# Hybrid layer: mLSTM, stick-breaking attention, memory attention, gated output projection

A Trainium2 kernel in raw Bass, and a series of changes to it. Each change is traced through the code, then its result is given.

The kernel normalizes the input and the memory, transposes them on pe, and keeps activations and weights as high and low F32R parts, so that each projection is three matmul passes of eight steps into one PSUM bank. act and dve empty the banks and count `pj_free`, pe counts `pj_done`, and pool or dve makes the low parts of the weights. Two trips over `hp` run the stick-breaking attention heads. They are followed by a convolution, memory attention, a chunked mLSTM recurrence and the output projection with its norm and residual. All buffers lie at fixed addresses and many share bytes over time. Only explicit semaphore waits order the engines, and `after(reg, k)` adds the offset `CR` to the counts that `start` raises at the beginning.

## The inputs

The reference program's inputs, by name, type and shape:

~~~text
x: float32 [1, 1024, 1024]
mem: float32 [1, 256, 1024]
g_pre: float32 [1024]
w_in: float32 [1024, 4104]
conv_w: float32 [4, 1024]
conv_b: float32 [1024]
i_bias: float32 [4]
f_bias: float32 [4]
g_mlstm_head: float32 [512]
g_sb_head: float32 [256]
g_mem_head: float32 [256]
g_mem: float32 [1024]
w_mem_kv: float32 [1024, 512]
w_out: float32 [1024, 1024]
g_post: float32 [1024]
~~~

## The kernel

This version passes the check below. Parts that the changes do not touch are left out, as marked.

~~~python
from contextlib import ExitStack
import concourse.bass as bass
from concourse import mybir
ALU = mybir.AluOpType
ACT = mybir.ActivationFunctionType
AX_X = mybir.AxisListType.X
F32 = mybir.dt.float32
F32R = mybir.dt.float32r
BF16 = mybir.dt.bfloat16
P = 128
S = 1024
D = 1024
KT = D // P
NT = S // P
HALF = 512
NM = 256
H = 4
DH = 128
DA = 64
CW = 4
VW = DH + 1
EPS = 1e-6
NEG = -1e30
C_QM, C_KM, C_VM, C_OM, C_ZM, C_IF = 0, 512, 1024, 1536, 2048, 2560
C_QS, C_KS, C_VS, C_ZS, C_QC, C_ZC = 2568, 2824, 3080, 3336, 3592, 3848
PT_CW, PT_CB, PT_GPRE, PT_GMEM, PT_GM, PT_GS, PT_GC, N_PT = 0, 32, 40, 48, 56, 60, 62, 64
T_KS, T_VS, T_ZS, T_SB, T_CONV, T_VM, T_OUT, T_END = 4, 8, 10, 12, 24, 32, 36, 44
G_KS, G_VS, G_ZS, G_SB, G_CONV, G_VM, G_END = 4, 12, 20, 24, 48, 64, 80
CR = 4
PARTS = 4
ROUNDS = NT // 2
def after(reg, k):
    return reg + (k + 1 + CR)
# ... lines 34 to 51 left out
def hybrid_layer(nc, x, mem, g_pre, w_in, conv_w, conv_b, i_bias, f_bias, g_mlstm_head, g_sb_head,
# ... lines 53 to 58 left out
    NSEG = len(seg_index)
    assert NSEG % 2 == 0
    with ExitStack() as ctx:
        def sem(name):
            return ctx.enter_context(nc.semaphore(name))
        at = {"next": -(-nc.sbuf_base // 64) * 64}
        size = {F32: 4, F32R: 4, BF16: 2}
        def region(nbytes):
            base = at["next"]
            at["next"] = base + -(-nbytes // 64) * 64
            assert at["next"] <= nc.sbuf_top
            return {"at": base, "end": at["next"]}
        def place(reg, name, shape, dt=F32):
            n = size[dt]
            for d in shape[1:]:
                n *= d
            t = nc.alloc_sbuf_tensor_at(name, shape, dt, offset=reg["at"])
            reg["at"] += -(-n // 64) * 64
            assert reg["at"] <= reg["end"], name
            return t
        def again(reg, back):
            return {"at": back, "end": reg["end"]}
        r_ht = region(2 * KT * S * 4)
# ... lines 82 to 93 left out
        xr = place(again(r_yg, b_yg), "xr", [P, NT, D])
        qkm = place(r_qk, "qkm", [P, KT, S])
        q = again(r_qk, b_qk)
        mt_hi = place(q, "mt_hi", [P, KT, NM], F32R)
        mt_lo = place(q, "mt_lo", [P, KT, NM], F32R)
        q = again(r_qk, b_qk)
        qk_s = place(q, "qk_s", [P, 4 * S])
        v_s = place(q, "v_s", [P, NT, H * DA])
        row_iw = place(q, "row_iw", [H, NT, P])
        row_e = place(q, "row_e", [H, NT, P])
        q = again(r_qk, b_qk)
        xt = place(q, "xt", [P, 2, D])
        ot = place(q, "ot", [P, 2, D])
        gpost = place(q, "gpost", [P, D])
        sq_out = place(q, "sq_out", [P, D])
        vm = place(r_vm, "vm", [P, NT * H * VW])
# ... lines 110 to 129 left out
        os_ = place(r_os, "os", [P, NT, H, DA])
        q = again(r_wk, b_wk)
        at_ = place(q, "at", [P, 2, HALF])
        ts = place(q, "ts", [P, 2, HALF])
        sq_in = place(again(r_wk, b_wk + 4096), "sq_in", [P, D])
        sq_odd_out = place(again(r_wk, b_wk + 8192), "sq_odd_out", [P, D])
        qz = place(q, "qz", [P, 2, 2, P])
        q = again(r_wk, b_wk)
        pc = place(q, "pc", [P, H, NM])
        pct = place(q, "pct", [P, 2 * HALF])
        sqc = place(q, "sqc", [P, 2 * H, DA])
        hnc = place(q, "hnc", [P, 2 * H, DA])
        qcz = place(q, "qcz", [P, H, P])
# ... lines 143 to 194 left out
        ps = ctx.enter_context(nc.psum_tensor("ps", [P, 8 * HALF], F32))
        def bank(b, n=HALF, off=0, parts=P):
            return ps[0:parts, b * HALF + off:b * HALF + off + n]
# ... lines 198 to 202 left out
        w_hi, w_lo = sem("w_hi"), sem("w_lo")
        gw_hi, gw_lo = sem("gw_hi"), sem("gw_lo")
        c_ready = sem("c_ready")
        pt_done, pt_ready = sem("pt_done"), sem("pt_ready")
        rs_ready = sem("rs_ready")
        xn_ready = sem("xn_ready")
        sq_odd = sem("sq_odd")
        tr_done = sem("tr_done")
        hi_done, lo_done = sem("hi_done"), sem("lo_done")
        pj_done = sem("pj_done")
        pj_free = [sem("pj_free0"), sem("pj_free1")]
        gt_ready = sem("gt_ready")
        rt_done = sem("rt_done")
# ... lines 216 to 256 left out
        def start(eng, name):
            for s_ in starts_at_cr[name]:
                eng.sem_inc(s_, CR)
        class Chain:
            def __init__(self, eng, s):
                self.eng, self.s, self.n, self.it, self.per, self.base = eng, s, 0, None, 0, 0
            def __call__(self, ins):
                ins.then_inc(self.s, 1)
                self.n += 1
                self.eng.wait_ge(self.s, self.n if self.it is None else self.it * self.per + self.n)
            def loop(self, it, per, first=0):
                self.n -= first * per
                self.it, self.per, self.base = it, per, self.n
            def end(self, end):
                assert self.n - self.base == self.per
                self.n, self.it = self.base + self.per * end, None
# ... lines 273 to 279 left out
            def raw(n, slot, src):
                sp.wait_ge(w_hi, n - 1)
                sp.wait_ge(w_lo, n - 1)
                sp.dma_start(wraw[:, :, P * slot:P * slot + P], src).then_inc(s_raw[slot], 16)
# ... lines 284 to 348 left out
            def residual_in(it, a):
                sp.wait_ge(ot_ready, after(it * 2, a - 2))
                sp.dma_start(xt[:, a, :], x[0][bass.ds(it * 256 + a * P, P), :]).then_inc(s_xt[a], 16)
            def result_out(it, a):
                sp.wait_ge(ot_ready, after(it * 2, a))
                sp.dma_start(out[0][bass.ds(it * 256 + a * P, P), :], ot[:, a, :]).then_inc(s_out[a], 16)
# ... lines 355 to 369 left out
        def _(pool):
# ... lines 371 to 389 left out
            pool.affine_select(out=maskd[:, :], in_=maskd[:, :], compare_op=ALU.is_ge, fill=NEG, base=0,
                               pattern=[[1, P]], channel_multiplier=-1).then_inc(c_ready, 1)
            def low(n, slot, dst=None, col=None):
                pool.wait_ge(w_hi, n + 1)
                raw = wraw[:, :, P * slot:P * slot + P]
                if dst is None:
                    hi, lo = whi[:, :, P * slot:P * slot + P], wlo[:, :, P * slot:P * slot + P]
                else:
                    hi, lo = ht_hi[:, :, col], ht_lo[:, :, col]
                pool.tensor_tensor(lo, raw, hi.bitcast(F32), ALU.subtract).then_inc(w_lo, 1)
            def low_by_dve(n, count):
                pool.wait_ge(w_lo, n)
                pool.wait_ge(dve_low, count)
                pool.sem_inc(w_lo, 1)
# ... lines 404 to 406 left out
            pool.tensor_tensor(wlo[:, :, 256:264], wraw[:, :, 256:264], whi[:, :, 256:264].bitcast(F32),
                               ALU.subtract).then_inc(gw_lo, 1)
            low(T_VS, 0)
            low_by_dve(T_VS + 1, 1)
            for n in range(T_ZS, T_SB):
                low(n, n % 2)
            pool.wait_ge(lo_done, 24)
            for half in range(2):
                pool.wait_ge(pj_free[half], G_VS // 2)
            with pool.Fori(0, 2) as hp:
                for what, j, part in order:
                    if what == "scores" and j % 2 == 0:
                        i = j // 2
                        pool.wait_ge(z_ready, after(hp * 16, 2 * i - 3))
                        pool.tensor_tensor(qz[:, i % 2, :, :],
                                           qk_s[:, bass.ds(hp * S + i * P, P)].unsqueeze(1).broadcast_to([P, 2, P]),
                                           own[:, :].unsqueeze(2).broadcast_to([P, 2, P]), ALU.mult).then_inc(q_staged, 1)
                    if what == "proj" and j % 2 == 1 and part == PARTS - 1:
                        low(T_SB + hp * 6 + j // 2, (j // 2) % 2)
            with pool.Fori(0, 4) as it:
                for a in range(2):
                    low(T_CONV + it * 2 + a, a)
            pool.wait_ge(pj_free[0], G_CONV // 2)
            pool.wait_ge(pj_free[1], G_CONV // 2)
            pool.wait_ge(av_done, after(0, 2 * NSEG - 1))
            pool.memset(r8[:, :], 1.0)
# ... lines 433 to 447 left out
            def stage(c0, a):
# ... lines 449 to 451 left out
                pool.tensor_tensor(kst[:, b, :, :], qkm[:, H:2 * H, tok],
                                   ones[:, :, :].broadcast_to([P, H, P]), ALU.mult).then_inc(k_staged, 1)
                pool.wait_ge(s_nm[b], c0 * 8 + 16 * (a // 2 + 1))
                pool.tensor_tensor(dm[:, b, :, :], dm[:, b, :, :],
                                   maskd[:, :].unsqueeze(1).broadcast_to([P, H, P]), ALU.add).then_inc(nm_masked, 1)
                pool.wait_ge(s_iw[b], c0 * 8 + 16 * (a // 2 + 1))
                pool.wait_ge(n_done, after(c0, a - 2))
                pool.tensor_tensor(qs2[:, b, :, :], qkm[:, 0:H, tok], iwb[:, b, :, :], ALU.mult).then_inc(q_scaled, 1)
            def low_out(c0, a):
                low(T_OUT + c0 + a, a % 2, True, bass.ds(c0 * P + a * P, P))
# ... lines 462 to 469 left out
            def residual(it, a, first=0):
                pool.wait_ge(on_ready, after(it * 2, a))
                pool.wait_ge(s_xt[a], it * 16 + 16)
                pool.tensor_tensor(ot[:, a, first:D], ot[:, a, first:D], xt[:, a, first:D], ALU.add).then_inc(ot_ready, 1)
# ... lines 474 to 479 left out
        def _(pe):
            LOW = 2 * KT
            WEIGHTS_STAY = [(0, i, k) for k in range(KT) for i in range(2)] + [(1, 0, k) for k in range(KT)]
            WEIGHTS_MOVE = [(i, 0, k) for k in range(KT) for i in range(2)] + [(0, 1, k) for k in range(KT)]
            def product(dst, stat, move, passes, lo, first=0, end=3 * KT, before=None):
                for n in range(first, end):
                    i, j, k = passes[n]
                    if n == LOW and lo is not None:
                        pe.wait_ge(w_lo, lo)
                    if before is not None and n % 2 == 0 and n < LOW:
                        before(k)
                    last = pe.matmul(dst, stat(i, k), move(j, k), start=(n == 0), stop=(n == 3 * KT - 1))
                return last
            start(pe, "pe")
            htp, wp, mtp = (ht_hi, ht_lo), (whi, wlo), (mt_hi, mt_lo)
            def feature_group(slot, half, lo, part=None, b=None, before=None):
                size = 3 * KT // PARTS
                first, end = (0, 3 * KT) if part is None else (size * part, size * (part + 1))
                return product(bank(half if b is None else b), lambda i, k: wp[i][:, k, P * slot:P * slot + P],
                               lambda j, k: htp[j][:, k, half * HALF:half * HALF + HALF],
                               WEIGHTS_STAY, lo, first, end, before)
            def token_group(tt, b, n, lo, src=htp):
                return product(bank(b, n), lambda i, k: src[i][:, k, P * tt:P * tt + P],
                               lambda j, k: wp[j][:, k, 0:n], WEIGHTS_MOVE, lo)
            pe.wait_ge(c_ready, 1)
            pe.wait_ge(s_par, 16 * 9)
            pe.transpose(bank(7, N_PT), prow[:, :], ident[0:N_PT, 0:N_PT]).then_inc(pt_done, 1)
            def turn_group(n, tiles, src, k):
                if n == 5:
                    pe.wait_ge(pt_ready, 1)
                if n >= 6:
                    pe.wait_ge(lo_done, n - 5)
                b = 2 + n % 6
                for i, t in enumerate(tiles):
                    last = pe.transpose(bank(b, P, P * i), src[:, t, P * k:P * k + P], ident[:, :])
                last.then_inc(tr_done, 1)
            pe.wait_ge(xn_ready, 2)
            for k in range(KT):
                turn_group(k, (0, 1), mraw, k)
            for n in range(2):
                pe.wait_ge(w_hi, n + 1)
                product(bank(n, NM), lambda i, k: wp[i][:, k, P * n:P * n + P], lambda j, k: mtp[j][:, k, :],
                        WEIGHTS_STAY, n + 1, before=None if n else (lambda k: pe.wait_ge(lo_done, k + 1))
                        ).then_inc(pj_done, 1)
            def turn_half(h2, first=0, end=KT):
                for k in range(first, end):
                    turn_group(8 + 8 * h2 + k, range(4 * h2, 4 * h2 + 4), xr, k)
            pe.wait_ge(xn_ready, 6)
            turn_half(0)
            pe.wait_ge(w_hi, 4)
            for n in range(2):
                pe.wait_ge(pj_free[n], 1)
                token_group(n, n, NM, 4, mtp).then_inc(pj_done, 1)
            pe.wait_ge(xn_ready, 10)
            turn_half(1, 0, 6)
            for g in range(4):
                half, a = g // 2, g % 2
                if half == 0:
                    pe.wait_ge(w_hi, T_KS + a + 1)
                pe.wait_ge(pj_free[a], G_KS // 2 + half)
                feature_group(a, half, T_KS + a + 1 if half == 0 else None, b=a,
                              before=(lambda k: pe.wait_ge(lo_done, 8 + 8 * half + k + 1)) if a == 0 else None
                              ).then_inc(pj_done, 1)
                if g == 0:
                    turn_half(1, 6, KT)
            for a in range(2):
                pe.wait_ge(w_hi, T_KS + 2 + a + 1)
                for half in range(2):
                    pe.wait_ge(pj_free[half], G_KS // 2 + 2 + a)
                    feature_group(a, half, T_KS + 2 + a + 1).then_inc(pj_done, 1)
            pe.wait_ge(w_hi, T_ZS)
            pe.wait_ge(gw_lo, 1)
            for tt in range(NT):
                pe.wait_ge(pj_free[tt % 2], G_VS // 2 + tt // 2)
                token_group(tt, tt % 2, 264, T_ZS).then_inc(pj_done, 1)
            pe.wait_ge(gt_ready, NT)
            for g in range(2):
                for tt in range(NT):
                    last = pe.transpose(bank(2 + 2 * g + tt // 4, P, P * (tt % 4), H),
                                        gt[:, tt, H * g:H * g + H], ident[:, :])
            last.then_inc(rt_done, 1)
            def turn_rows():
                pe.wait_ge(row_dve, 15)
                for r, row in enumerate((row_a, row_d, row_b)):
                    for c in range(NT):
                        last = pe.transpose(bank(6, H, (r * NT + c) * H), row[:, c, :], ident[0:H, 0:H])
                last.then_inc(ct_done, 1)
            for a in range(2):
                pe.wait_ge(w_hi, T_ZS + a + 1)
                for half in range(2):
                    pe.wait_ge(pj_free[half], G_ZS // 2 + a)
                    for part in range(PARTS):
                        if a == half == 1 and part == PARTS - 1:
                            turn_rows()
                        last = feature_group(a, half, T_ZS + a + 1, part)
                    last.then_inc(pj_done, 1)
            pe.wait_ge(ct_free, 1)
            with pe.Fori(0, 2) as hp:
                for what, j, part in order:
                    if what == "proj":
                        tile, half = j // 2, j % 2
                        if part == 0:
                            if half == 0:
                                pe.wait_ge(w_hi, hp * 6 + (T_SB + tile + 1))
                            pe.wait_ge(pj_free[half], hp * 6 + (G_SB // 2 + tile))
                        last = feature_group(tile % 2, half, hp * 6 + (T_SB + tile + 1), part)
                        if part == PARTS - 1:
                            last.then_inc(pj_done, 1)
                        continue
                    i, hh = j // 2, j % 2
                    if what == "scores":
                        n = P * (i + 1)
                        pe.wait_ge(q_staged, after(hp * 8, i))
                        pe.wait_ge(sg_ready, after(hp * 16, j - 2))
                        for lo in range(0, n, HALF):
                            w = min(HALF, n - lo)
                            pe.matmul(bank(2 + 2 * hh + lo // HALF, w), qz[:, i % 2, hh, :],
                                      qk_s[:, bass.ds(hp * S + (2 * S + lo), w)], start=True, stop=(lo + w < n))
                        pe.matmul(bank(2 + 2 * hh + i // 4, P, P * (i % 4)), identb[:, :], maskb[:, :],
                                  start=False, stop=True).then_inc(z_ready, 1)
                    elif what == "turn":
                        g = seg_index[(j, part)]
                        pe.wait_ge(a_ready, after(hp * 16, j))
                        pe.wait_ge(t_ev, after(hp * NSEG, g - 1))
# ... lines 604 to 616 left out
            with pe.Fori(0, 4) as it:
                for a in range(2):
                    pe.wait_ge(w_hi, it * 2 + (T_CONV + a + 1))
                    for half in range(2):
                        pe.wait_ge(pj_free[half], it * 2 + (G_CONV // 2 + a))
                        feature_group(a, half, it * 2 + (T_CONV + a + 1)).then_inc(pj_done, 1)
            def v_group(n):
                if n % NT == 0:
                    pe.wait_ge(w_hi, T_VM + 2 * (n // NT) + 2)
                pe.wait_ge(pj_free[n % 2], G_VM // 2 + n // 2)
                token_group(n % NT, n % 2, 256, T_VM + 2 * (n // NT) + 2).then_inc(pj_done, 1)
            def turn_out(b):
                pe.wait_ge(hn_ready, after(0, b))
# ... lines 630 to 704 left out
            def chunk_round(c0, first=False, final=False):
                m_outputs(c0, 0)
                m_scores(c0, 1)
                if not first:
                    m_turn(c0, -1)
                m_outputs(c0, 1)
                if not final:
                    m_scores(c0, 2)
                m_turn(c0, 0)
# ... lines 714 to 722 left out
            def output(reg, a, half):
                y = (y_first[0][:, :, :], y_first[1][:, :, :]) if a == 0 else (whi[:, :, P:2 * P], wlo[:, :, P:2 * P])
                return product(bank(2 * a + half), lambda i, k: y[i][:, k, :],
                               lambda j, k: htp[j][:, k, HALF * half:HALF * half + HALF], WEIGHTS_MOVE,
                               T_OUT + 4 * half + 4 if isinstance(reg, int) and reg == 0 else None)
# ... lines 728 to 744 left out
        def _(act):
            start(act, "act")
            chain = Chain(act, self_act)
            def func(dst, src, f, **kw):
                return act.activation(dst, src, f, **kw)
            act.preload_act_table_set("natural_log_exp_and_others")
            act.wait_ge(c_ready, 1)
            def high(n, slot, half_n, freed, col=None):
                act.wait_ge(s_raw[slot], half_n * 16 + 16)
                act.wait_ge(pj_done, freed)
                dst = whi[:, :, P * slot:P * slot + P] if col is None else ht_hi[:, :, col]
                func(dst, wraw[:, :, P * slot:P * slot + P], ACT.Copy).then_inc(w_hi, 1)
# ... lines 757 to 766 left out
            def split_high(n, dst, width, g):
                act.wait_ge(tr_done, n + 1)
                func(dst, bank(2 + n % 6, width), ACT.Copy, scale=g).then_inc(hi_done, 1)
            act.wait_ge(pt_ready, 1)
            for k in range(KT):
                split_high(k, mt_hi[:, k, :], NM, pt[:, PT_GMEM + k:PT_GMEM + k + 1])
                if k % 4 == 3:
                    n = k // 4
                    act.wait_ge(s_raw[n], 16)
                    func(whi[:, :, P * n:P * n + P], wraw[:, :, P * n:P * n + P], ACT.Copy).then_inc(w_hi, 1)
            def x_rms(i):
                act.wait_ge(s_x[i], 16)
                chain(func(sq_in[:, :], xr[:, 2 * i, :], ACT.Square, accum_out=ssx[:, 2 * i:2 * i + 1]))
                act.wait_ge(sq_odd, i + 1)
                chain(func(ssx[:, 2 * i:2 * i + 2], ssx[:, 2 * i:2 * i + 2], ACT.Ln, bias=epsc[:, :], scale=1.0 / D))
                func(rsx[:, 2 * i:2 * i + 2], ssx[:, 2 * i:2 * i + 2], ACT.Exp, scale=-0.5).then_inc(rs_ready, 1)
            def x_high(h2, ks_=range(KT)):
                for k in ks_:
                    split_high(8 + 8 * h2 + k, ht_hi[:, k, HALF * h2:HALF * h2 + HALF], HALF,
                               pt[:, PT_GPRE + k:PT_GPRE + k + 1])
# ... lines 787 to 794 left out
            high(4, 0, 2, 4)
            high(5, 1, 2, 4)
            act.wait_ge(s_gw, 16)
            func(whi[:, :, 256:264], wraw[:, :, 256:264], ACT.Copy).then_inc(gw_hi, 1)
            def sb_copy(g, tile, half, b):
                act.wait_ge(pj_done, g + 1)
                func(qk_s[:, tile * S + half * HALF:tile * S + half * HALF + HALF], bank(b), ACT.Copy
                     ).then_inc(pj_free[b], 1)
            x_high(1, range(0, 6))
            sb_copy(G_KS, 0, 0, 0)
            x_high(1, range(6, KT))
            sb_copy(G_KS + 1, 1, 0, 1)
            sb_copy(G_KS + 2, 0, 1, 0)
            high(T_KS + 2, 0, T_KS // 2 + 1, G_KS + 3)
# ... lines 809 to 817 left out
            flat = lambda r: r[:, :, :].rearrange("h c t -> h (c t)")
            func(flat(row_a), ps[0:H, 2 * HALF:4 * HALF], ACT.Identity, bias=ifb[:, 0:1]).then_inc(row_act, 1)
            func(flat(row_m), ps[0:H, 4 * HALF:6 * HALF], ACT.Identity, bias=ifb[:, 1:2]).then_inc(row_act, 1)
            def raw_gate(n):
                a, half = n // 2, n % 2
                act.wait_ge(pj_done, G_ZS + n + 1)
                func(yg[:, 4 + a, HALF * half:HALF * half + HALF], bank(half), ACT.Copy).then_inc(pj_free[half], 1)
            raw_gate(0)
            act.wait_ge(row_dve, 1)
            func(flat(row_b), flat(row_b), ACT.Exp, scale=-1.0).then_inc(row_act, 1)
            act.wait_ge(row_act, 3)
            func(flat(row_b), flat(row_b), ACT.Ln, bias=onec[0:H, :]).then_inc(row_act, 1)
            raw_gate(1)
            high(T_SB, 0, T_SB // 2, G_ZS + 2)
# ... lines 832 to 845 left out
            with act.Fori(0, 2) as hp:
                for what, j, part in order:
                    if what == "scores":
# ... lines 849 to 854 left out
                        z = ps[:, (2 + 2 * hh) * HALF:(2 + 2 * hh) * HALF + n]
                        func(keep[:, hh, 0:n], z, ACT.Sigmoid, scale=-(DA ** -0.5)).then_inc(kp_ready, 1)
                        func(beta[:, hh, 0:n], z, ACT.Sigmoid, scale=DA ** -0.5).then_inc(sg_ready, 1)
                    if what == "proj" and part == PARTS - 1:
                        tile, half = j // 2, j % 2
                        act.wait_ge(pj_done, hp * 12 + (G_SB + j + 1))
                        tok = slice(HALF * half, HALF * half + HALF)
                        ygf = yg[:, :, :].rearrange("p m t -> p (m t)")
                        if tile < 2:
                            func(ygf[:, bass.ds(hp * (2 * S) + (tile * S + half * HALF), HALF)], bank(half), ACT.Sigmoid
                                 ).then_inc(pj_free[half], 1)
                        elif tile < 4:
                            act.wait_ge(ts_free, after(hp * 4, j - 4 - 2))
# ... lines 868 to 873 left out
            for n in range(4):
                a, half = n // 2, n % 2
                act.wait_ge(pj_free[half], G_ZS // 2 + a + 1)
                if n < 2:
                    act.wait_ge(ts_free, after(0, 2 * 4 - 1))
                else:
                    act.wait_ge(zs_gate, n - 1)
                func(ts[:, n % 2, :], yg[:, 4 + a, HALF * half:HALF * half + HALF], ACT.Sigmoid).then_inc(zs_sig, 1)
            act.wait_ge(s_rows[1], 16)
            act.wait_ge(cb_zero, 1)
            with act.Fori(0, 4) as it:
                for a in range(2):
                    m = it * 2 + a
                    for half in range(2):
                        act.wait_ge(pj_done, it * 4 + (G_CONV + 2 * a + half + 1))
                        act.wait_ge(cv_sum, after(it * 2, a - 2))
                        func(cb[:, a, 3 + HALF * half:3 + HALF * half + HALF], bank(half), ACT.Copy
                             ).then_inc(pj_free[half], 1)
                    high(None, a, it + (T_CONV // 2 + 1), it * 4 + (G_CONV + 2 * a + 2))
                    for half in range(2):
                        act.wait_ge(pj_free[half], it * 2 + (G_CONV // 2 + a + 1))
                    qk = qkm[:, :, :].rearrange("p m t -> p (m t)")[:, bass.ds(m * S, S)]
                    func(qk, cb[:, a, 3:3 + S], ACT.Identity, bias=pt[:, bass.ds(m + PT_CB, 1)],
# ... lines 897 to 902 left out
            def probabilities(b):
                act.wait_ge(mx_ready, after(0, b))
                act.wait_ge(pt2_done, after(0, b - 1))
                for h in range(H):
                    c = func(pc[:, h, :], bank(2 + h // 2, NM, NM * (h % 2)), ACT.Exp, bias=nmx[:, h:h + 1],
                             scale=DA ** -0.5, accum_out=sums[:, h:h + 1])
                c.then_inc(p_ready, 1)
            def v_copy(n):
                u, tt = n // NT, n % NT
                act.wait_ge(pj_done, G_VM + n + 1)
                func(vm4[:, tt, 2 * u:2 * u + 2, 0:DH],
                     bank(n % 2, 2 * DH).rearrange("p (a e) -> p a e", a=2), ACT.Copy).then_inc(pj_free[n % 2], 1)
            def decays(c0, a):
                b = a % 2
                act.wait_ge(nm_masked, after(c0, a))
                for h in range(H):
                    c = func(dm[:, b, h, :], dm[:, b, h, :], ACT.Exp, bias=col(c0, 0, a, h))
                c.then_inc(d_ready, 1)
            def col(c0, r, a, h):
                return cols[:, :, :].rearrange("p r n -> p (r n)")[:, bass.ds(c0 * H + (r * NT * H + a * H + h), 1)]
            probabilities(0)
            act.wait_ge(cv_out, after(0, 7))
            for b in range(NT):
                v_copy(2 * b)
                act.wait_ge(pt2_done, after(0, b))
                act.wait_ge(oc_done, after(0, b - 1))
                func(pct[:, HALF:2 * HALF], bank(5), ACT.Copy).then_inc(pa_ev, 1)
                if b < NT - 1:
                    v_copy(2 * b + 1)
                if b == NT // 2 - 1:
                    for a in range(2):
                        high(None, a, 1 + T_VM // 2, G_VM + NT)
                if b < NT - 1:
                    probabilities(b + 1)
                act.wait_ge(ssc_ready, after(0, b - 1))
                func(sqc[:, 0:H, :].rearrange("p h e -> p (h e)"), os_[:, b, :, :].rearrange("p h e -> p (h e)"),
                     ACT.Square)
                act.wait_ge(oc_done, after(0, b))
                func(sqc[:, H:2 * H, :].rearrange("p h e -> p (h e)"), bank(6, H * DA), ACT.Square
                     ).then_inc(sqc_ready, 1)
                if b == NT - 1:
                    decays(0, 0)
                act.wait_ge(ssc_ready, after(0, b))
                chain(func(l8[:, :], u8[:, :], ACT.Ln, bias=epsc[:, :], scale=1.0 / DA))
                func(l8[:, :], l8[:, :], ACT.Exp, scale=-0.5).then_inc(rsc_ready, 1)
            def weighted_keys(c0, a):
                b = a % 2
                act.wait_ge(kt_done, after(c0, a))
                act.wait_ge(kv_done, after(c0, a - 2))
                for h in range(H):
                    c = func(kw[:, b, h, :], bank(1, P, P * h), ACT.Copy, scale=col(c0, 1, a, h))
                c.then_inc(kw_ready, 1)
# ... lines 955 to 963 left out
            def head_rms(c0, a):
                act.wait_ge(ssm_ready, after(c0, a))
                chain(func(l4[:, :], u4[:, :], ACT.Ln, bias=epsc[:, :], scale=1.0 / DH))
                func(l4[:, :], l4[:, :], ACT.Exp, scale=-0.5).then_inc(rsm_ready, 1)
            def chunk_round(c0, half_tile, final=False):
                for a in range(2):
                    more = not (final and a == 1)
                    if more:
                        decays(c0, a + 1)
                    numerators(c0, a)
                    if more:
                        weighted_keys(c0, a + 1)
                    high(None, a, half_tile, G_END, bass.ds(c0 * P + a * P, P))
                    head_rms(c0, a)
            v_copy(2 * NT - 1)
            weighted_keys(0, 0)
            chunk_round(0, T_OUT // 2)
            with act.Fori(1, ROUNDS - 1) as it:
                chain.loop(it, 2, 1)
                chunk_round(it * 2, it + T_OUT // 2)
            chain.end(ROUNDS - 1)
            def y_high(reg, a):
                act.wait_ge(yo_done, after(reg * 2, a - 2))
                func(y_first[0][:, :, :] if a == 0 else whi[:, :, P:2 * P], yg[:, :, bass.ds(reg * 256 + a * P, P)],
                     ACT.Copy).then_inc(y_hi, 1)
            y_high(0, 0)
            chunk_round(NT - 2, ROUNDS - 1 + T_OUT // 2, final=True)
            act.wait_ge(ygm_done, after(0, NT - 1))
            def out_rms(it, a):
                act.wait_ge(yo_done, after(it * 2, a))
                chain(func(sq_out[:, :], ps[:, 2 * a * HALF:(2 * a + 2) * HALF], ACT.Square, accum_out=sso[:, a:a + 1]))
                chain(func(sso[:, a:a + 1], sso[:, a:a + 1], ACT.Ln, bias=epsc[:, :], scale=1.0 / D))
                act.wait_ge(on_ready, after(it * 2, a - 2))
                func(rso[:, a:a + 1], sso[:, a:a + 1], ACT.Exp, scale=-0.5).then_inc(rso_ready, 1)
            y_high(0, 1)
            act.wait_ge(s_gp, 16)
# ... lines 1000 to 1015 left out
        def _(dve):
# ... lines 1017 to 1025 left out
            def scale(i, src, t, at0):
                dve.wait_ge(rs_ready, i + 1)
                for k in range(2):
                    dve.tensor_scalar(src[:, t + k, :], src[:, t + k, :], rsx[:, at0 + k:at0 + k + 1], None,
                                      ALU.mult).then_inc(xn_ready, 1)
            def x_low(h2):
                for k in range(KT):
# ... lines 1033 to 1035 left out
                    dve.scalar_tensor_tensor(out=ht_lo[:, k, tok], in0=bank(2 + n % 6),
                                             scalar=pt[:, PT_GPRE + k:PT_GPRE + k + 1],
                                             in1=ht_hi[:, k, tok].bitcast(F32), op0=ALU.mult, op1=ALU.subtract
                                             ).then_inc(lo_done, 1)
            scale(0, mraw, 0, 8)
            dve.wait_ge(pt_ready, 1)
            for k in range(KT):
                dve.wait_ge(hi_done, k + 1)
                dve.scalar_tensor_tensor(out=mt_lo[:, k, :], in0=bank(2 + k % 6, NM),
                                         scalar=pt[:, PT_GMEM + k:PT_GMEM + k + 1],
                                         in1=mt_hi[:, k, :].bitcast(F32), op0=ALU.mult, op1=ALU.subtract
                                         ).then_inc(lo_done, 1)
            squares(0)
            squares(1)
            scale(1, xr, 0, 0)
            scale(2, xr, 2, 2)
            for n in range(2):
                dve.wait_ge(pj_done, n + 1)
                dve.tensor_copy(k_c[:, n, :], bank(n, NM)).then_inc(pj_free[n], 1)
            x_low(0)
            squares(2)
# ... lines 1057 to 1059 left out
            for n in range(2):
                dve.wait_ge(pj_done, n + 3)
                dve.tensor_copy(v_c[:, n, :], bank(n, NM)).then_inc(pj_free[n], 1)
            x_low(1)
            def low(n):
                dve.wait_ge(w_hi, n + 1)
                dve.tensor_tensor(wlo[:, :, P:2 * P], wraw[:, :, P:2 * P], whi[:, :, P:2 * P].bitcast(F32),
                                  ALU.subtract).then_inc(dve_low, 1)
            low(T_VS + 1)
            for tt in range(NT):
                dve.wait_ge(pj_done, G_VS + tt + 1)
                dve.tensor_copy(gt[:, tt, :], bank(tt % 2, 8, 256)).then_inc(gt_ready, 1)
                dve.tensor_copy(v_s[:, tt, :], bank(tt % 2, 256)).then_inc(pj_free[tt % 2], 1)
            step = Chain(dve, row_dve)
            flat = lambda r: r[:, :, :].rearrange("h c t -> h (c t)")
            dve.wait_ge(row_act, 2)
            step(dve.scalar_tensor_tensor(out=flat(row_b), in0=flat(row_m), scalar=-1.0, in1=flat(row_m),
                                          op0=ALU.mult, op1=ALU.max))
            step(dve.memset(flat(row_d), 1.0))
            step(dve.memset(row_d[:, :, 0:1], 0.0))
            step(dve.memset(flat(row_e), 0.0))
            dve.wait_ge(row_act, 4)
            step(dve.scalar_tensor_tensor(out=flat(row_m), in0=flat(row_m), scalar=0.0, in1=flat(row_b),
                                          op0=ALU.min, op1=ALU.subtract))
            step(dve.tensor_tensor_scan(flat(row_b), flat(row_d), flat(row_m), 0.0, ALU.mult, ALU.add))
            step(dve.tensor_tensor(flat(row_a), flat(row_a), flat(row_b), ALU.subtract))
            step(dve.tensor_copy(bl_[:, :], row_b[:, :, P - 1]))
            step(dve.tensor_copy(row_e[:, 1:NT, 0], bl_[:, 0:NT - 1]))
            step(dve.tensor_tensor_scan(flat(row_m), flat(row_e), flat(row_a), 0.0, ALU.add, ALU.max))
            step(dve.tensor_copy(ml[:, :], row_m[:, :, P - 1]))
            step(dve.memset(mp[:, 0:1], 0.0))
            step(dve.tensor_tensor(mp[:, 1:NT], bl_[:, 0:NT - 1], ml[:, 0:NT - 1], ALU.add))
            step(dve.tensor_tensor(row_d[:, :, :], row_a[:, :, :], ml[:, :].unsqueeze(2).broadcast_to([H, NT, P]),
                                   ALU.subtract))
            step(dve.scalar_tensor_tensor(out=flat(row_b), in0=flat(row_b), scalar=-1.0, in1=flat(row_m),
                                          op0=ALU.mult, op1=ALU.subtract))
            step(dve.tensor_tensor(row_iw[:, :, :], mp[:, :].unsqueeze(2).broadcast_to([H, NT, P]), row_m[:, :, :],
                                   ALU.subtract))
            step(dve.tensor_scalar(flat(row_m), flat(row_m), -1.0, None, ALU.mult))
            with dve.Fori(0, 2) as hp:
                chain.loop(hp, 16 + 4)
                ygf = yg[:, :, :].rearrange("p m t -> p (m t)")
                def shares(j):
                    hh, n = j % 2, P * (j // 2 + 1)
                    dve.wait_ge(kp_ready, after(hp * 16, j))
                    chain(dve.tensor_tensor_scan(keep[:, hh, n - 1::-1], keep[:, hh, n - 1::-1], keep[:, hh, n - 1::-1],
# ... lines 1106 to 1109 left out
                def gates(j):
# ... lines 1111 to 1120 left out
                    elif tile == 4:
                        dve.wait_ge(gs_ready, after(hp * 6, j - 4))
                        y = ygf[:, bass.ds(hp * S + (6 * S + half * HALF), HALF)]
                        dve.scalar_tensor_tensor(out=y, in0=bank(half), scalar=pt[:, bass.ds(hp + PT_GC, 1)], in1=y,
                                                 op0=ALU.mult, op1=ALU.mult).then_inc(pj_free[half], 1)
                    elif tile == 5:
                        dve.wait_ge(pj_done, hp * 12 + (G_SB + j + 1))
                        dve.tensor_copy(q_c[:, :, :].rearrange("p m t -> p (m t)")[
                            :, bass.ds(hp * S + half * HALF, HALF)], bank(half)).then_inc(pj_free[half], 1)
# ... lines 1130 to 1165 left out
            def maximum(b):
                dve.wait_ge(sc_done, after(0, b))
                chain(dve.tensor_reduce(mx[:, :], ps[:, 2 * HALF:4 * HALF].rearrange("p (h m) -> p h m", h=H),
                                        AX_X, ALU.max))
                dve.tensor_scalar(nmx[:, :], mx[:, :], -(DA ** -0.5), None, ALU.mult).then_inc(mx_ready, 1)
# ... lines 1171 to 1193 left out
            def gate(b):
                dve.wait_ge(yt_done, after(0, b))
                y = yg[:, 4:8, P * b:P * b + P]
                dve.tensor_tensor(y, y, bank(7).rearrange("p (m t) -> p m t", m=4), ALU.mult).then_inc(y_done, 1)
# ... lines 1198 to 1231 left out
            def denominators(c0, a):
                dve.wait_ge(ns_ready, after(c0, a))
                chain(dve.scalar_tensor_tensor(out=den[:, :], in0=ns[:, a, :, DH], scalar=-1.0, in1=ns[:, a, :, DH],
                                               op0=ALU.mult, op1=ALU.max))
                chain(dve.tensor_tensor(den[:, :], den[:, :], cols[:, 2, bass.ds(c0 * H + a * H, H)], ALU.max))
                chain(dve.reciprocal(r4[:, :], den[:, :]))
# ... lines 1238 to 1245 left out
            def mean_squares(c0, a):
                dve.wait_ge(sqm_ready, after(c0, a))
                chain(dve.tensor_reduce(ss4[:, :], sqm[:, :, :], AX_X, ALU.add))
                chain(dve.tensor_tensor(ss4[:, :], ss4[:, :], r4[:, :], ALU.mult))
                dve.tensor_tensor(u4[:, :], ss4[:, :], r4[:, :], ALU.mult).then_inc(ssm_ready, 1)
            def normed(c0, a):
                dve.wait_ge(rsm_ready, after(c0, a))
                chain(dve.tensor_tensor(cf4[:, :], l4[:, :], r4[:, :], ALU.mult))
                dve.wait_ge(ym_done, after(c0, a - 2))
                dve.tensor_tensor(hnm[:, a, :, :], ns[:, a, :, 0:DH], cf4[:, :].unsqueeze(2).broadcast_to([P, H, DH]),
                                  ALU.mult).then_inc(hnm_ready, 1)
            def gated(c0, a):
                b = a % 2
                dve.wait_ge(ym_done, after(c0, a))
                y = yg[:, 0:H, bass.ds(c0 * P + a * P, P)]
                dve.tensor_tensor(y, y, bank(2 + b).rearrange("p (h t) -> p h t", h=H), ALU.mult).then_inc(ygm_done, 1)
            def chunk_round(c0, first=False, final=False):
                for a in range(2):
                    new_state(c0, a)
                    if not (final and a == 1):
                        decayed_scores(c0, a + 1)
                    denominators(c0, a)
                    mean_squares(c0, a)
                    if not (first and a == 0):
                        gated(c0, a - 1)
                    normed(c0, a)
# ... lines 1272 to 1278 left out
            def y_low(reg, a):
                hi, lo = (y_first[0][:, :, :], y_first[1][:, :, :]) if a == 0 else (whi[:, :, P:2 * P], wlo[:, :, P:2 * P])
                dve.wait_ge(y_hi, after(reg * 2, a))
                dve.tensor_tensor(lo, yg[:, :, bass.ds(reg * 256 + a * P, P)], hi.bitcast(F32), ALU.subtract
                                  ).then_inc(y_lo, 1)
# ... lines 1284 to 1286 left out
            def out_norm(it, a):
                dve.wait_ge(rso_ready, after(it * 2, a))
                dve.wait_ge(s_out[a], it * 16 + 16)
                dve.scalar_tensor_tensor(out=ot[:, a, :], in0=ps[:, 2 * a * HALF:(2 * a + 2) * HALF],
                                         scalar=rso[:, a:a + 1], in1=gpost[:, :], op0=ALU.mult, op1=ALU.mult
                                         ).then_inc(on_ready, 1)
# ... lines 1293 to 1311 left out
_INS = ["x", "mem", "g_pre", "w_in", "conv_w", "conv_b", "i_bias", "f_bias", "g_mlstm_head", "g_sb_head",
        "g_mem_head", "g_mem", "w_mem_kv", "w_out", "g_post"]
def kernel(**inputs):
# ... lines 1315 to 1320 left out
    for name in _INS:
        a = _np.ascontiguousarray(inputs[name])
        arrays[f"in_{name}_dram"] = a
        args.append(nc.dram_tensor(f"in_{name}_dram", a.shape, _mybir.dt.from_np(a.dtype), kind="ExternalInput").ap())
    args.append(nc.dram_tensor("out_dram", (1, S, D), _mybir.dt.float32, kind="ExternalOutput").ap())
    args.append(nc.dram_tensor("rows_dram", (2, H, S), _mybir.dt.float32, kind="Internal").ap())
# ... lines 1327 to 1330 left out
~~~

## The check

Each version is built for the chip and then run in the instruction-level simulator with its race detector on. The run must end, and the outputs must be finite and agree with the reference within bounds. A version can fail by a data race (a PSUM bank conflict among them), a semaphore race, a deadlock, NaN or inf, wrong values, a read of memory that it has not written, or a refusal by the build. The simulator fills memory that was never written with NaN and refuses most reads of bytes that still belong to an earlier tile.

## Change 1, to the kernel above

~~~diff
--- before.py
+++ after.py
@@ -97,10 +97,10 @@
         mt_hi = place(q, "mt_hi", [P, KT, NM], F32R)
         mt_lo = place(q, "mt_lo", [P, KT, NM], F32R)
         q = again(r_qk, b_qk)
-        qk_s = place(q, "qk_s", [P, 4 * S])
+        q_s = place(q, "q_s", [P, 2 * S])
+        k_s_hi = place(q, "k_s_hi", [P, 2 * S], F32R)
+        k_s_lo = place(q, "k_s_lo", [P, 2 * S], F32R)
         v_s = place(q, "v_s", [P, NT, H * DA])
-        row_iw = place(q, "row_iw", [H, NT, P])
-        row_e = place(q, "row_e", [H, NT, P])
         q = again(r_qk, b_qk)
         xt = place(q, "xt", [P, 2, D])
         ot = place(q, "ot", [P, 2, D])
@@ -133,7 +133,11 @@
         ts = place(q, "ts", [P, 2, HALF])
         sq_in = place(again(r_wk, b_wk + 4096), "sq_in", [P, D])
         sq_odd_out = place(again(r_wk, b_wk + 8192), "sq_odd_out", [P, D])
-        qz = place(q, "qz", [P, 2, 2, P])
+        qf = place(q, "qf", [P, 2, P])
+        qz = [place(q, name, [P, 2, 2, P], F32R) for name in ("qz_hi", "qz_lo")]
+        q = again(r_wk, b_wk)
+        row_iw = place(q, "row_iw", [H, NT, P])
+        row_e = place(q, "row_e", [H, NT, P])
         q = again(r_wk, b_wk)
         pc = place(q, "pc", [P, H, NM])
         pct = place(q, "pct", [P, 2 * HALF])
@@ -206,6 +210,7 @@
         pt_done, pt_ready = sem("pt_done"), sem("pt_ready")
         rs_ready = sem("rs_ready")
         xn_ready = sem("xn_ready")
+        ks_high = sem("ks_high")
         sq_odd = sem("sq_odd")
         tr_done = sem("tr_done")
         hi_done, lo_done = sem("hi_done"), sem("lo_done")
@@ -414,15 +419,21 @@
             for half in range(2):
                 pool.wait_ge(pj_free[half], G_VS // 2)
             with pool.Fori(0, 2) as hp:
+                chain.loop(hp, 16)
                 for what, j, part in order:
                     if what == "scores" and j % 2 == 0:
                         i = j // 2
                         pool.wait_ge(z_ready, after(hp * 16, 2 * i - 3))
-                        pool.tensor_tensor(qz[:, i % 2, :, :],
-                                           qk_s[:, bass.ds(hp * S + i * P, P)].unsqueeze(1).broadcast_to([P, 2, P]),
-                                           own[:, :].unsqueeze(2).broadcast_to([P, 2, P]), ALU.mult).then_inc(q_staged, 1)
+                        chain(pool.tensor_tensor(
+                            qf[:, :, :], q_s[:, bass.ds(hp * S + i * P, P)].unsqueeze(1).broadcast_to([P, 2, P]),
+                            own[:, :].unsqueeze(2).broadcast_to([P, 2, P]), ALU.mult))
+                        chain(pool.tensor_tensor(qz[0][:, i % 2, :, :], qf[:, :, :],
+                                                 ones[:, :, :].broadcast_to([P, 2, P]), ALU.mult))
+                        pool.tensor_tensor(qz[1][:, i % 2, :, :], qf[:, :, :], qz[0][:, i % 2, :, :].bitcast(F32),
+                                           ALU.subtract).then_inc(q_staged, 1)
                     if what == "proj" and j % 2 == 1 and part == PARTS - 1:
                         low(T_SB + hp * 6 + j // 2, (j // 2) % 2)
+            chain.end(2)
             with pool.Fori(0, 4) as it:
                 for a in range(2):
                     low(T_CONV + it * 2 + a, a)
@@ -593,8 +604,10 @@
                         pe.wait_ge(sg_ready, after(hp * 16, j - 2))
                         for lo in range(0, n, HALF):
                             w = min(HALF, n - lo)
-                            pe.matmul(bank(2 + 2 * hh + lo // HALF, w), qz[:, i % 2, hh, :],
-                                      qk_s[:, bass.ds(hp * S + (2 * S + lo), w)], start=True, stop=(lo + w < n))
+                            for a, b in ((0, 0), (0, 1), (1, 0)):
+                                pe.matmul(bank(2 + 2 * hh + lo // HALF, w), qz[a][:, i % 2, hh, :],
+                                          (k_s_hi, k_s_lo)[b][:, bass.ds(hp * S + lo, w)], start=(a == b == 0),
+                                          stop=(a == 1 and lo + w < n))
                         pe.matmul(bank(2 + 2 * hh + i // 4, P, P * (i % 4)), identb[:, :], maskb[:, :],
                                   start=False, stop=True).then_inc(z_ready, 1)
                     elif what == "turn":
@@ -798,8 +811,11 @@
             func(whi[:, :, 256:264], wraw[:, :, 256:264], ACT.Copy).then_inc(gw_hi, 1)
             def sb_copy(g, tile, half, b):
                 act.wait_ge(pj_done, g + 1)
-                func(qk_s[:, tile * S + half * HALF:tile * S + half * HALF + HALF], bank(b), ACT.Copy
-                     ).then_inc(pj_free[b], 1)
+                cols_ = slice(tile % 2 * S + half * HALF, tile % 2 * S + half * HALF + HALF)
+                if tile < 2:
+                    func(q_s[:, cols_], bank(b), ACT.Copy).then_inc(pj_free[b], 1)
+                else:
+                    func(k_s_hi[:, cols_], bank(b), ACT.Copy).then_inc(ks_high, 1)
             x_high(1, range(0, 6))
             sb_copy(G_KS, 0, 0, 0)
             x_high(1, range(6, KT))
@@ -879,7 +895,6 @@
                 else:
                     act.wait_ge(zs_gate, n - 1)
                 func(ts[:, n % 2, :], yg[:, 4 + a, HALF * half:HALF * half + HALF], ACT.Sigmoid).then_inc(zs_sig, 1)
-            act.wait_ge(s_rows[1], 16)
             act.wait_ge(cb_zero, 1)
             with act.Fori(0, 4) as it:
                 for a in range(2):
@@ -1065,6 +1080,11 @@
                 dve.wait_ge(w_hi, n + 1)
                 dve.tensor_tensor(wlo[:, :, P:2 * P], wraw[:, :, P:2 * P], whi[:, :, P:2 * P].bitcast(F32),
                                   ALU.subtract).then_inc(dve_low, 1)
+            for n in range(4):
+                b, cols_ = n % 2, slice(HALF * n, HALF * n + HALF)
+                dve.wait_ge(ks_high, n + 1)
+                dve.tensor_tensor(k_s_lo[:, cols_], bank(b), k_s_hi[:, cols_].bitcast(F32), ALU.subtract
+                                  ).then_inc(pj_free[b], 1)
             low(T_VS + 1)
             for tt in range(NT):
                 dve.wait_ge(pj_done, G_VS + tt + 1)
@@ -1096,6 +1116,7 @@
             step(dve.tensor_tensor(row_iw[:, :, :], mp[:, :].unsqueeze(2).broadcast_to([H, NT, P]), row_m[:, :, :],
                                    ALU.subtract))
             step(dve.tensor_scalar(flat(row_m), flat(row_m), -1.0, None, ALU.mult))
+            dve.wait_ge(s_rows[1], 16)
             with dve.Fori(0, 2) as hp:
                 chain.loop(hp, 16 + 4)
                 ygf = yg[:, :, :].rearrange("p m t -> p (m t)")
~~~

The change splits the scores operands into high and low F32R parts (`qz`, `k_s_hi`, `k_s_lo`), stages the masked query in one buffer `qf`, and moves `row_iw` and `row_e` into the work region. Two things are to be checked: whether each write of `qf` is ordered after the previous `i`'s last read of it, and whether `row_iw` and `row_e` are fully read before `at_` and `ts` overwrite them.

Each even `j` gives pool three `tensor_tensor` instructions. The first writes `qf`, and the second and third read it. The first two go through `chain`, which raises a pool semaphore and waits for it; the third, the subtract into `qz[1]`, raises only `q_staged`, which pool does not wait for in this loop. Before the next write pool waits for `z_ready` at `after(hp * 16, 2 * i - 3)`. At hp = 0 and i = 1 that is 4, the `CR` offset alone, so no score group need have run. `low` waits only for `w_hi`. The write of `qf` for i = 1 is therefore unordered after the subtract of i = 0 that reads the same single slot.

By the Trainium skill's "GPSIMD Engine Reference", each core keeps to its own 16 partitions and finishes its share before starting the next instruction, so a chip takes no harm; the detector's rule is broken.

`row_e` is last read in step 10 of `step`, and pe starts the loop's groups only after `row_dve` 15. `dve.wait_ge(s_rows[1], 16)` precedes dve's loop. That place holds.

Verdict: it fails with a data race.

Result: the version failed with a data race.

~~~text
RaceCondition: Single-core race (core 0)
WRITE(qf_85) without proper synchronization with prior op READ(qf_85) which is Pool instruction #36, but this WRITE is only synchronized with Pool instructions through #35.
Prior Instruction I-554 :  PL TensorTensor wait:S[self_pool]>=R[Pool_tmp_551] out=[dt.float32r@qz_lo_87_set:[[512, 128], [1, 256]]] in=[dt.float32@qf_85_set:[[256, 128], [1, 256]], dt.float32@qz_hi_86_set:[[512, 128], [1, 256]]] op=AluOpType.subtract  update:S[q_staged]++1
Current Instruction I-558 :  PL TensorTensor out=[dt.float32@qf_85_set:[[256, 128], [1, 256]]] in=[dt.float32@q_s_56_set:R[Pool_tmp_563][[2048, 128], [0, 2], [1, 128]], dt.float32@own_117_set:[[2, 128], [1, 2], [0, 128]]] op=AluOpType.mult  update:S[self_pool]++1
~~~

## Change 2, to the kernel above

~~~diff
--- before.py
+++ after.py
@@ -530,8 +530,6 @@
             for n in range(2):
                 pe.wait_ge(pj_free[n], 1)
                 token_group(n, n, NM, 4, mtp).then_inc(pj_done, 1)
-            pe.wait_ge(xn_ready, 10)
-            turn_half(1, 0, 6)
             for g in range(4):
                 half, a = g // 2, g % 2
                 if half == 0:
@@ -541,7 +539,8 @@
                               before=(lambda k: pe.wait_ge(lo_done, 8 + 8 * half + k + 1)) if a == 0 else None
                               ).then_inc(pj_done, 1)
                 if g == 0:
-                    turn_half(1, 6, KT)
+                    pe.wait_ge(xn_ready, 10)
+                    turn_half(1)
             for a in range(2):
                 pe.wait_ge(w_hi, T_KS + 2 + a + 1)
                 for half in range(2):
@@ -558,21 +557,16 @@
                     last = pe.transpose(bank(2 + 2 * g + tt // 4, P, P * (tt % 4), H),
                                         gt[:, tt, H * g:H * g + H], ident[:, :])
             last.then_inc(rt_done, 1)
-            def turn_rows():
-                pe.wait_ge(row_dve, 15)
-                for r, row in enumerate((row_a, row_d, row_b)):
-                    for c in range(NT):
-                        last = pe.transpose(bank(6, H, (r * NT + c) * H), row[:, c, :], ident[0:H, 0:H])
-                last.then_inc(ct_done, 1)
             for a in range(2):
                 pe.wait_ge(w_hi, T_ZS + a + 1)
                 for half in range(2):
                     pe.wait_ge(pj_free[half], G_ZS // 2 + a)
-                    for part in range(PARTS):
-                        if a == half == 1 and part == PARTS - 1:
-                            turn_rows()
-                        last = feature_group(a, half, T_ZS + a + 1, part)
-                    last.then_inc(pj_done, 1)
+                    feature_group(a, half, T_ZS + a + 1).then_inc(pj_done, 1)
+            pe.wait_ge(row_dve, 15)
+            for r, row in enumerate((row_a, row_d, row_b)):
+                for c in range(NT):
+                    last = pe.transpose(bank(6, H, (r * NT + c) * H), row[:, c, :], ident[0:H, 0:H])
+            last.then_inc(ct_done, 1)
             pe.wait_ge(ct_free, 1)
             with pe.Fori(0, 2) as hp:
                 for what, j, part in order:
~~~

The change makes pe run all of `turn_half(1)` after the first key/query `feature_group`, and transposes the gate rows after all four z groups. Two things are to be checked: whether that first group and the waits of `turn_half(1)` need nothing that act or dve signals only after later `tr_done` counts, and whether `row_dve` reaches 15 and bank 6 is free when the row transposes run.

The first group waits for `w_hi` 5, `w_lo` 5, `pj_free[0]` 2 and `lo_done` 9 to 16. act reaches `w_hi` 5 in `high(4, 0, 2, 4)`, ahead of `x_high(1, range(0, 6))`. dve's `v_c` copy and `x_low(0)` stand ahead of `x_low(1)`, and pool's `low` waits only for `w_hi`. None of them needs `tr_done` above 16. `turn_half(1)` turns groups 16 to 23 behind `lo_done` 11 to 18. Only 17 and 18 belong to `x_low(1)`, and they need groups 16 and 17, which are issued first. act's `sb_copy(G_KS, 0, 0, 0)` needs `pj_done` 5, already issued.

The fourth z group's last part, passes 18 to 23, contains no wait, since `w_lo` is taken at pass 16. Issuing it before the rows adds no need. Step 15 needs `row_act` 4, and act's `raw_gate(0)` before that needs only `pj_done` 21, the first z group. Steps 16 and 17 write `row_iw` and `row_m`, which are not transposed here. Bank 6 last held turn group 22; pe passed `lo_done` 24 at g = 2, and z groups use banks 0 and 1.

Verdict: it passes the check.

Result: the version passed the check.

## Change 3, to the kernel above

~~~diff
--- before.py
+++ after.py
@@ -97,10 +97,10 @@
         mt_hi = place(q, "mt_hi", [P, KT, NM], F32R)
         mt_lo = place(q, "mt_lo", [P, KT, NM], F32R)
         q = again(r_qk, b_qk)
-        qk_s = place(q, "qk_s", [P, 4 * S])
+        q_s = place(q, "q_s", [P, 2 * S])
+        k_s_hi = place(q, "k_s_hi", [P, 2 * S], F32R)
+        k_s_lo = place(q, "k_s_lo", [P, 2 * S], F32R)
         v_s = place(q, "v_s", [P, NT, H * DA])
-        row_iw = place(q, "row_iw", [H, NT, P])
-        row_e = place(q, "row_e", [H, NT, P])
         q = again(r_qk, b_qk)
         xt = place(q, "xt", [P, 2, D])
         ot = place(q, "ot", [P, 2, D])
@@ -133,7 +133,11 @@
         ts = place(q, "ts", [P, 2, HALF])
         sq_in = place(again(r_wk, b_wk + 4096), "sq_in", [P, D])
         sq_odd_out = place(again(r_wk, b_wk + 8192), "sq_odd_out", [P, D])
-        qz = place(q, "qz", [P, 2, 2, P])
+        qf = place(q, "qf", [P, 2, 2, P])
+        qz = [place(q, name, [P, 2, 2, P], F32R) for name in ("qz_hi", "qz_lo")]
+        q = again(r_wk, b_wk)
+        row_iw = place(q, "row_iw", [H, NT, P])
+        row_e = place(q, "row_e", [H, NT, P])
         q = again(r_wk, b_wk)
         pc = place(q, "pc", [P, H, NM])
         pct = place(q, "pct", [P, 2 * HALF])
@@ -206,6 +210,7 @@
         pt_done, pt_ready = sem("pt_done"), sem("pt_ready")
         rs_ready = sem("rs_ready")
         xn_ready = sem("xn_ready")
+        ks_high = sem("ks_high")
         sq_odd = sem("sq_odd")
         tr_done = sem("tr_done")
         hi_done, lo_done = sem("hi_done"), sem("lo_done")
@@ -414,15 +419,21 @@
             for half in range(2):
                 pool.wait_ge(pj_free[half], G_VS // 2)
             with pool.Fori(0, 2) as hp:
+                chain.loop(hp, 16)
                 for what, j, part in order:
                     if what == "scores" and j % 2 == 0:
                         i = j // 2
                         pool.wait_ge(z_ready, after(hp * 16, 2 * i - 3))
-                        pool.tensor_tensor(qz[:, i % 2, :, :],
-                                           qk_s[:, bass.ds(hp * S + i * P, P)].unsqueeze(1).broadcast_to([P, 2, P]),
-                                           own[:, :].unsqueeze(2).broadcast_to([P, 2, P]), ALU.mult).then_inc(q_staged, 1)
+                        chain(pool.tensor_tensor(
+                            qf[:, i % 2, :, :], q_s[:, bass.ds(hp * S + i * P, P)].unsqueeze(1).broadcast_to([P, 2, P]),
+                            own[:, :].unsqueeze(2).broadcast_to([P, 2, P]), ALU.mult))
+                        chain(pool.tensor_tensor(qz[0][:, i % 2, :, :], qf[:, i % 2, :, :],
+                                                 ones[:, :, :].broadcast_to([P, 2, P]), ALU.mult))
+                        pool.tensor_tensor(qz[1][:, i % 2, :, :], qf[:, i % 2, :, :], qz[0][:, i % 2, :, :].bitcast(F32),
+                                           ALU.subtract).then_inc(q_staged, 1)
                     if what == "proj" and j % 2 == 1 and part == PARTS - 1:
                         low(T_SB + hp * 6 + j // 2, (j // 2) % 2)
+            chain.end(2)
             with pool.Fori(0, 4) as it:
                 for a in range(2):
                     low(T_CONV + it * 2 + a, a)
@@ -593,8 +604,10 @@
                         pe.wait_ge(sg_ready, after(hp * 16, j - 2))
                         for lo in range(0, n, HALF):
                             w = min(HALF, n - lo)
-                            pe.matmul(bank(2 + 2 * hh + lo // HALF, w), qz[:, i % 2, hh, :],
-                                      qk_s[:, bass.ds(hp * S + (2 * S + lo), w)], start=True, stop=(lo + w < n))
+                            for a, b in ((0, 0), (0, 1), (1, 0)):
+                                pe.matmul(bank(2 + 2 * hh + lo // HALF, w), qz[a][:, i % 2, hh, :],
+                                          (k_s_hi, k_s_lo)[b][:, bass.ds(hp * S + lo, w)], start=(a == b == 0),
+                                          stop=(a == 1 and lo + w < n))
                         pe.matmul(bank(2 + 2 * hh + i // 4, P, P * (i % 4)), identb[:, :], maskb[:, :],
                                   start=False, stop=True).then_inc(z_ready, 1)
                     elif what == "turn":
@@ -798,8 +811,11 @@
             func(whi[:, :, 256:264], wraw[:, :, 256:264], ACT.Copy).then_inc(gw_hi, 1)
             def sb_copy(g, tile, half, b):
                 act.wait_ge(pj_done, g + 1)
-                func(qk_s[:, tile * S + half * HALF:tile * S + half * HALF + HALF], bank(b), ACT.Copy
-                     ).then_inc(pj_free[b], 1)
+                cols_ = slice(tile % 2 * S + half * HALF, tile % 2 * S + half * HALF + HALF)
+                if tile < 2:
+                    func(q_s[:, cols_], bank(b), ACT.Copy).then_inc(pj_free[b], 1)
+                else:
+                    func(k_s_hi[:, cols_], bank(b), ACT.Copy).then_inc(ks_high, 1)
             x_high(1, range(0, 6))
             sb_copy(G_KS, 0, 0, 0)
             x_high(1, range(6, KT))
@@ -879,7 +895,6 @@
                 else:
                     act.wait_ge(zs_gate, n - 1)
                 func(ts[:, n % 2, :], yg[:, 4 + a, HALF * half:HALF * half + HALF], ACT.Sigmoid).then_inc(zs_sig, 1)
-            act.wait_ge(s_rows[1], 16)
             act.wait_ge(cb_zero, 1)
             with act.Fori(0, 4) as it:
                 for a in range(2):
@@ -1065,6 +1080,11 @@
                 dve.wait_ge(w_hi, n + 1)
                 dve.tensor_tensor(wlo[:, :, P:2 * P], wraw[:, :, P:2 * P], whi[:, :, P:2 * P].bitcast(F32),
                                   ALU.subtract).then_inc(dve_low, 1)
+            for n in range(4):
+                b, cols_ = n % 2, slice(HALF * n, HALF * n + HALF)
+                dve.wait_ge(ks_high, n + 1)
+                dve.tensor_tensor(k_s_lo[:, cols_], bank(b), k_s_hi[:, cols_].bitcast(F32), ALU.subtract
+                                  ).then_inc(pj_free[b], 1)
             low(T_VS + 1)
             for tt in range(NT):
                 dve.wait_ge(pj_done, G_VS + tt + 1)
@@ -1096,6 +1116,7 @@
             step(dve.tensor_tensor(row_iw[:, :, :], mp[:, :].unsqueeze(2).broadcast_to([H, NT, P]), row_m[:, :, :],
                                    ALU.subtract))
             step(dve.tensor_scalar(flat(row_m), flat(row_m), -1.0, None, ALU.mult))
+            dve.wait_ge(s_rows[1], 16)
             with dve.Fori(0, 2) as hp:
                 chain.loop(hp, 16 + 4)
                 ygf = yg[:, :, :].rearrange("p m t -> p (m t)")
~~~

The change splits the scores operands into high and low F32R parts, stages the masked query in a two-slot `qf`, and moves `row_iw` and `row_e` into the work region. Two things are to be checked: whether the `z_ready` wait orders each write of a `qf` slot after that slot's earlier reads, and whether `row_iw` and `row_e` are fully read before `at_` and `ts` overwrite them.

Each i writes `qf[:, i % 2, :, :]`, reads it in a chained multiply, and reads it again in the subtract that raises `q_staged`. The slot's earlier subtract is that of i - 2. Pool's wait, `after(hp * 16, 2 * i - 3)`, names score group 2(i - 2) + 1, and pe issues that group behind `pe.wait_ge(q_staged, after(hp * 8, i - 2))`. At hp = 1 with i = 0 and 1 it names groups 13 and 15 of the first trip, those of i = 6 and 7. Every reuse of a slot follows its last read.

`at_` has 2 * 512 * 4 = 4096 bytes at `b_wk` and `ts` the next 4096. `row_iw` and `row_e` lie on exactly these, and `qf` starts at 8192. `row_iw` is written in step 16. `dve.wait_ge(s_rows[1], 16)`, which act used before writing `qkm` over the old `row_iw`, now precedes dve's loop with `shares`, and pe's `turn` entries wait for `a_ready`. `row_e` is last read in step 10. For tile 2 act waits for `pj_done` 29 before `ts_free`, and pe issues that group after `pe.wait_ge(row_dve, 15)`. Both buffers are read before they are overwritten.

Verdict: it passes the check.

Result: the version passed the check.

## Change 4, on top of change 3

~~~diff
--- before.py
+++ after.py
@@ -515,9 +515,8 @@
             pe.wait_ge(c_ready, 1)
             pe.wait_ge(s_par, 16 * 9)
             pe.transpose(bank(7, N_PT), prow[:, :], ident[0:N_PT, 0:N_PT]).then_inc(pt_done, 1)
+            pe.wait_ge(pt_ready, 1)
             def turn_group(n, tiles, src, k):
-                if n == 5:
-                    pe.wait_ge(pt_ready, 1)
                 if n >= 6:
                     pe.wait_ge(lo_done, n - 5)
                 b = 2 + n % 6
@@ -527,13 +526,13 @@
             pe.wait_ge(xn_ready, 2)
             for k in range(KT):
                 turn_group(k, (0, 1), mraw, k)
+            pe.wait_ge(lo_done, 8)
             for n in range(2):
                 pe.wait_ge(w_hi, n + 1)
                 product(bank(n, NM), lambda i, k: wp[i][:, k, P * n:P * n + P], lambda j, k: mtp[j][:, k, :],
-                        WEIGHTS_STAY, n + 1, before=None if n else (lambda k: pe.wait_ge(lo_done, k + 1))
-                        ).then_inc(pj_done, 1)
-            def turn_half(h2, first=0, end=KT):
-                for k in range(first, end):
+                        WEIGHTS_STAY, n + 1).then_inc(pj_done, 1)
+            def turn_half(h2):
+                for k in range(KT):
                     turn_group(8 + 8 * h2 + k, range(4 * h2, 4 * h2 + 4), xr, k)
             pe.wait_ge(xn_ready, 6)
             turn_half(0)
@@ -541,8 +540,6 @@
             for n in range(2):
                 pe.wait_ge(pj_free[n], 1)
                 token_group(n, n, NM, 4, mtp).then_inc(pj_done, 1)
-            pe.wait_ge(xn_ready, 10)
-            turn_half(1, 0, 6)
             for g in range(4):
                 half, a = g // 2, g % 2
                 if half == 0:
@@ -552,7 +549,8 @@
                               before=(lambda k: pe.wait_ge(lo_done, 8 + 8 * half + k + 1)) if a == 0 else None
                               ).then_inc(pj_done, 1)
                 if g == 0:
-                    turn_half(1, 6, KT)
+                    pe.wait_ge(xn_ready, 10)
+                    turn_half(1)
             for a in range(2):
                 pe.wait_ge(w_hi, T_KS + 2 + a + 1)
                 for half in range(2):
~~~

The change makes pe wait for `pt_ready` once before the transposes and for `lo_done` 8 once before the memory products, and runs all of `turn_half(1)` after the first `feature_group`. Two things are to be checked: whether `lo_done` can reach 8 with no memory product issued, and whether that first group and `turn_half(1)` need nothing that act or dve signals only after later `tr_done` counts.

pe issues turn groups 0 to 7 ahead of the new wait, and only groups 6 and 7 wait, for `lo_done` 1 and 2. For each k act's `split_high` needs `tr_done` k + 1, and dve's subtraction needs `hi_done` k + 1 and raises `lo_done`. In between, act waits for the first load of each raw slot, and sp issues loads 0 and 1 with no wait for `w_hi` or `w_lo`. The products signal only `pj_done`, which dve first waits for at the `k_c` copies, behind this loop. So `lo_done` reaches 8 with no product issued, and all of `mt_hi` and `mt_lo` is then written. act and dve pass their own `pt_ready` waits before they use any turned group.

Group g = 0 needs `lo_done` up to 16, from `x_low(0)`; `pj_free[0]` 2, from the `v_c` copy; and `w_hi` 5, from `high(4, 0, 2, 4)`, which precedes `x_high(1, range(0, 6))`. `turn_half(1)` needs `lo_done` 11 to 18. 17 and 18 follow from groups 16 and 17, its own first two. act's copy between the two `x_high(1, ...)` calls needs `pj_done` 5, already issued.

Verdict: it passes the check.

Result: the version passed the check.
